# A change to a kernel

A Trainium2 kernel in raw Bass. Each change is traced through the code before it is run; then its result is given, and at the end why.

## The inputs

From the reference program:

~~~python
D_MODEL = 1024
BATCH = 1
SEQ = 256
DEPTH = 2
D_MIX = D_MODEL
HG_HEADS = 4
HG_DK = 128
HG_DV = 128
HG_W = HG_HEADS * HG_DV
HG_CHUNK = 64
NSA_HEADS = 8
NSA_KV_HEADS = 2
NSA_DH = 64
NSA_G = NSA_HEADS // NSA_KV_HEADS
NSA_W = NSA_HEADS * NSA_DH
KV_W = NSA_KV_HEADS * NSA_DH
CMP_BLOCK = 32
CMP_STRIDE = 16
CMP_HIDDEN = 128
SLC_BLOCK = 64
SLC_TOPK = 16
SLC_Q_BLOCK = 64
WINDOW = 512
Q_BLOCK = 128
FORCE_SCORE = 1e4
ROPE_THETA = 500000.0
ROPE_DIM = NSA_DH // 4
PLE_DIM = 256
RMS_EPS = 1e-6
IN_SPLITS = (HG_W,) * 5 + (NSA_W,) + (KV_W,) * 6 + (3 * NSA_HEADS, NSA_W)
IN_COLS = 5 * HG_W + NSA_W + 6 * KV_W + 3 * NSA_HEADS + NSA_W
N_EVEN = (DEPTH + 1) // 2
N_ODD = DEPTH // 2
LRU_WIDTH = D_MODEL // 2
LRU_HEADS = 8
LRU_HEAD_DIM = LRU_WIDTH // LRU_HEADS
LRU_CONV = 4
LRU_C = 8.0
LRU_MIN_RAD = 0.9
LRU_MAX_RAD = 0.999
SC_WIDTH = D_MODEL // 2
SC_CONV = 3
EVEN_IN = 2 * LRU_WIDTH + 3 * SC_WIDTH
SGU_WIDTH = D_MODEL // 2
SGU_HEADS = 8
CHUNK = 128
FOX_HEADS = 8
def setup_inputs(seed=0):
    out = dict(first_inputs(seed))
    for name, value in second_inputs(seed + 1).items():
        if name != "x":
            out[name + "_2"] = value
    return out
def setup_inputs(seed=0):
    import zlib
    import numpy as np
    out = dict(_drawn_inputs(seed))
    spreads = {}
    factors = {'hgrn_onorm_g': 4.602,
     'nsa_qnorm_g': 8.0,
     'nsa_knorm_g': 8.0,
     'cmp_pe': 4.902,
     'ple_norm_g': 5.378,
     'lru_ba_2': 8.0,
     'lru_bx_2': 5.257,
     'sgu_norm_2': 5.59,
     'fox_bf_2': 4.945,
     'sgu_b_2': 2.892}
    for name, (base, spread) in spreads.items():
        noise = np.random.default_rng([zlib.crc32(name.encode()), seed]).standard_normal(out[name].shape)
        drawn = base * np.exp(spread * noise) if base else spread * noise
        out[name] = __import__('jax').numpy.asarray(drawn.astype(out[name].dtype))
    for name, factor in factors.items():
        out[name] = (out[name] * factor).astype(out[name].dtype)
    return out
~~~

## The kernel

This version passes the check below. Parts that the changes do not touch are left out, as marked.

~~~python
from contextlib import ExitStack
import numpy as np
import concourse.bass as bass
from concourse import mybir
P = 128
T = 256
NT = T // P
D = 1024
ND = D // P
DEPTH = 2
HALF = 512
NH4 = HALF // P
IN1 = 4376
PLE = 256
FF = 2816
NFF = FF // P
# ... lines 17 to 111 left out
    def put(key, src, c0, n, split=True):
# ... lines 113 to 128 left out
LOADS, LOAD_NO, SPLIT_NO = panel_plan()
# ... lines 130 to 133 left out
SPLIT_KEYS = list(SPLIT_NO)
def build(nc, a, out):
    fills = {}
    bank_fills = [0] * 8
    with ExitStack() as ctx:
        def sb(name, cols, dt=F32):
            return ctx.enter_context(nc.sbuf_tensor(name, [P, cols], dt))
        sems = {}
        def sem(name):
            if name not in sems:
                sems[name] = ctx.enter_context(nc.semaphore(name))
            return sems[name]
        PS = ctx.enter_context(nc.psum_tensor("ps", [P, 4096], F32))
        ps = [PS[:, 512 * b:512 * (b + 1)] for b in range(8)]
# ... lines 148 to 169 left out
        VC = sb("vectors", NVT * P)
# ... lines 171 to 175 left out
        SPC = sb("lru_rate", 40)
# ... lines 177 to 196 left out
        UK = sb("k_rope_terms", 1024)
        KZ = sb("k_padded", 2048)
# ... lines 199 to 203 left out
        SS = sb("small", 256)
# ... lines 205 to 253 left out
        FINAL, OUT, TS = UK[:, :], KZ, SS[:, 0:8]
# ... lines 255 to 257 left out
        def full(eng, name):
            b, k = fills[name]
            eng.wait_ge(psum_full[b], k + 1)
# ... lines 261 to 265 left out
        def bank(name):
            return ps[fills[name][0]]
# ... lines 268 to 270 left out
        for name, rows in VEC_ROWS:
# ... lines 272 to 276 left out
            while done_rows < rows:
                at = VEC_AT[name] + done_rows
                n = min(rows - done_rows, P - at % P)
                for c0 in ((0, 64) if wide64 else (0,)):
                    vec_dmas.append((at // P, at % P, n, c0, c0 + (64 if wide64 else P),
# ... lines 282 to 327 left out
        taps_ready, first_back_done = sem("ffn_first_taps_ready"), sem("ffn_second_taps_done")
        silu_ready, act_ready = sem("ffn_silu_ready"), sem("ffn_hidden_ready")
        down_done, half_done = sem("ffn_down_done"), sem("half_by_token_done")
# ... lines 331 to 337 stand in the diff
        ones, head_ones = const("ones"), const("head_ones")
        ffn_base = {}
        gains = {2 * l: ("norm_g", 8 * l) for l in range(DEPTH)}
# ... lines 341 to 350 left out
        up_halves = [PS[:, 1024 * h:1024 * (h + 1)].rearrange("p (j s t) -> p j s t", j=2, s=2) for h in range(2)]
# ... lines 352 to 360 left out
        def _(pe):
# ... lines 362 to 377 left out
            def freed(key, when, place):
                panel_free[key] = when
                while next_split[0] < len(SPLIT_KEYS):
# ... lines 381 to 385 left out
                    if loaded_before not in SPLIT_NO and loaded_before not in panel_free:
                        break
                    split_from[q] = place
# ... lines 389 to 392 left out
            def split(key):
                pe.wait_ge(low_ready, SPLIT_NO[key] + 1)
            def raw_panel(key, nk=ND, n=512):
                return raw[LOAD_NO[key] % SLOTS][:, 0:nk * n].rearrange("p (k n) -> p k n", k=nk)
            def parts(key, nk=ND, n=256):
                s = SPLIT_NO[key] % SLOTS
# ... lines 399 to 403 left out
            def chunk(dst, w, col, mixed=None, normed=None):
                for k in range(ND):
                    if mixed is not None:
                        pe.wait_ge(y_ready, 4 * mixed + k // 2 + 1)
                    if normed is not None:
                        pe.wait_ge(xn_ready, 8 * normed + k + 1)
# ... lines 410 to 423 left out
            def two_chunks(name, b, key, mixed=None, normed=None):
                begin(name, b)
                split(key)
                for j in range(2):
                    ins = chunk(ps[b][:, j * T:(j + 1) * T], parts(key), j * P, mixed if j == 0 else None,
                                normed if j == 0 else None)
                done(name, ins)
                release(key)
            def first_two(names, b, keys, nidx, sum_bank=0, sum_at=None):
                x = [(uh[k], ul[k]) if nidx in gains else (xh3[:, k, :], xl3[:, k, :]) for k in range(ND)]
                for i in range(2):
                    if names:
                        begin(names[i], b[i])
                    split(keys[i])
                    for k in range(ND):
# ... lines 439 to 444 left out
                        for j in range(2):
                            ins = product3(ps[b[i]][:, j * T:(j + 1) * T],
                                           [t[:, k, j * P:(j + 1) * P] for t in parts(keys[i])],
                                           x[k], k == 0 and j == 0, True, skip_group_check=True)
                    if names:
                        done(names[i], ins)
# ... lines 451 to 457 stand in the diff
                    split(key)
                    if normed:
                        pe.wait_ge(xn_ready, NKH * (h + 1))
                    for n in range(NT):
# ... lines 462 to 467 stand in the diff
                        freed(key, (half_done, halves[0]), len(order_of) - 1)
                        if between:
                            between()
                release(keys[1])
# ... lines 472 to 540 left out
            def scores(tag, u, q, keys, forget=None):
# ... lines 542 to 544 left out
                for n in range(NT):
                    w, c = (n + 1) * P, n * P
                    for r in range(2):
                        h = slice(64 * r, 64 * r + 64)
                        pe.matmul(ps[b[r]][:, c:c + w], q[h, n * P:(n + 1) * P], keys[h, r, 0:w],
# ... lines 550 to 563 left out
            def masks(tag, j):
                for r in range(2):
                    begin(f"{tag}W{r}_{j}", 2 + r)
                    begin(f"{tag}D{r}_{j}", 4 + r)
# ... lines 568 to 571 left out
            def scores_of_kinds(tag, j, q, keys):
                for n, w, b, name in ((1, T, 2, "W"), (0, P, 4, "D")):
                    for r in range(2):
                        h = slice(64 * r, 64 * r + 64)
                        ins = pe.matmul(ps[b + r][:, 0:2 * w].rearrange("p (k s) -> p k s", k=2),
                                        q[h, n * P:(n + 1) * P], keys[h, :, r, 0:w], start=False, stop=True,
# ... lines 578 to 621 left out
            for l in range(DEPTH):
# ... lines 623 to 625 left out
                else:
                    first_two([f"hf{g}_{l}" for g in range(2)], (1, 2), [(f"hf{g}", l) for g in range(2)], nidx,
                              0, (1, 1))
                    for g in range(2):
                        two_chunks(f"hq{g}_{l}", 3 + g, (f"hq{g}", l), normed=nidx if g == 0 else None)
                tokens([f"hi{n}_{l}" for n in range(NT)], 5, [(f"hi{h}", l) for h in range(2)], normed=l == 0)
# ... lines 632 to 663 left out
                def gate_chunk():
                    if not gate_chunks:
                        return
                    name, g, j = gate_chunks.pop(0)
                    key = (f"{name}{g}", l)
                    b = 6 if key[0] == "hgo0" else 0
                    if j == 0:
                        begin(f"{name}{g}_{l}", b)
                        split(key)
                    ins = chunk(ps[b][:, j * T:(j + 1) * T], parts(key), j * P)
                    if j == 1:
                        done(f"{name}{g}_{l}", ins)
                        release(key)
                        todo(("copy", f"{name}{g}"))
# ... lines 678 to 700 left out
                tokens([f"vv{n}_{l}" for n in range(NT)], 5, [(f"vv{h}", l) for h in range(2)], VV,
# ... lines 702 to 712 left out
                    ins = pe.matmul(ps[3][:, kv * 32:(kv + 1) * 32], HP[:, kv * P:(kv + 1) * P],
                                    const("sum_of_four"), start=True, stop=True)
# ... lines 715 to 724 stand in the diff
                product(f"vc_{l}", 3, 64, HIDV[:, :], W2[:, P:P + 64])
                todo(("cmp_kv",))
                gate_chunk()
# ... lines 728 to 738 left out
                gate_chunk()
# ... lines 740 to 756 left out
                gate_chunk()
# ... lines 758 to 771 left out
                gate_chunk()
# ... lines 773 to 783 left out
                gate_chunk()
# ... lines 785 to 818 left out
                def turned(u):
                    turn(f"n{l}", u, pidx + u)
                    todo(("turned", u))
                gate_chunk()
                todo(("normalise", 0))
                todo(("normalise", 1))
                masks(f"n{l}", 1)
                pair_scores(1)
                turned(0)
                gate_chunk()
                turned(1)
                todo(("normalise", 2))
                todo(("mix", 0))
                todo(("normalise", 3))
                gate_chunk()
# ... lines 834 to 837 left out
                turned(2)
                todo(("mixed_high", 0))
                gate_chunk()
                turned(3)
                todo(("normalise", 4))
                todo(("mixed_low", 0))
                todo(("mix", 1))
                todo(("normalise", 5))
                todo(("mixed_high", 1))
                todo(("mixed_low", 1))
                gate_chunk()
# ... lines 849 to 856 left out
                turned(4)
                output_rows(0, range(0, 4))
                turned(5)
                todo(("normalise", 6))
# ... lines 861 to 897 left out
            for l in range(DEPTH):
                L = DEPTH + l
                todo = noting(L)
                if l == 0:
                    def panels(*names):
                        for name, b in names:
                            for g in range(2):
                                two_chunks(f"{name}{g}", b + g, (f"{name}{g}", L),
                                           normed=nidx if (name, g) == ("ga", 0) else None)
                    first_two(["xa0", "xa1"], (1, 2), [("xa0", L), ("xa1", L)], nidx, 0, (1, 1))
# ... lines 908 to 920 left out
                else:
                    first_two(["fq0", "fq1"], (1, 2), [("fq0", L), ("fq1", L)], nidx, 0, (1, 2))
                    for g in range(2):
                        two_chunks(f"fk{g}", 3 + g, (f"fk{g}", L), normed=nidx if g == 0 else None)
                    landed(("ff", L))
# ... lines 926 to 931 left out
                    release(("ff", L))
                    tokens(["zg0", "zg1"], 0, [("zg0", L), ("zg1", L)])
# ... lines 934 to 943 left out
                    for g in range(2):
                        two_chunks(f"zu{g}", 5 + g, (f"zu{g}", L))
# ... lines 946 to 952 left out
                    def pair_scores(p):
# ... lines 954 to 962 left out
                        for n, w, b, name in ((1, T, 2, "W"), (0, P, 4, "D")):
# ... lines 964 to 987 left out
                    def weigh(u):
                        b = 1 + u // 2
                        if u == 0:
                            drained(pe, "fv1")
# ... lines 992 to 999 left out
                    def output_rows(g, ks):
                        key, b = (f"wo{g}", L), out_banks[g]
# ... lines 1002 to 1004 left out
                        for j in range(2):
                            for k in ks:
                                pe.wait_ge(y_ready, 4 * L + k // 2 + 1)
# ... lines 1008 to 1013 left out
                    def turned(u):
                        turn("f", u, pidx + u)
                        todo(("turned", u))
                    def first_value_half():
# ... lines 1018 to 1020 left out
                        todo(("normalise", 1))
                        mix_tokens(1)
                        pair_scores(1)
# ... lines 1024 to 1033 stand in the diff
                    turned(2)
                    todo(("normalise", 3))
                    output_rows(1, range(0, 4))
                    turned(3)
# ... lines 1038 to 1046 left out
                    normed_last[nidx] = "fv1"
                nidx += 1
                if l == 0:
                    output(f"wm_{l}_", L)
# ... lines 1051 to 1053 left out
                q0 = SPLIT_NO[("gate", l, 0)]
# ... lines 1055 to 1077 left out
                def residual_by_token():
                    for n in range(NT):
                        for h in range(2):
                            b = 4 + 2 * n + h
                            begin(f"res{n}{h}", b)
# ... lines 1083 to 1085 left out
                def down_by_token(par, w, close):
                    for n in range(NT):
                        t = slice(n * P, (n + 1) * P)
                        for h in range(2):
# ... lines 1090 to 1093 left out
                            if close:
                                done(f"res{n}{h}", ins)
# ... lines 1096 to 1173 left out
        def _(act):
# ... lines 1175 to 1179 left out
            def f(dst, src, func, **kw):
                return nc.scalar.activation(dst, src, func, **kw)
# ... lines 1182 to 1192 left out
            def split_high(place, most=len(SPLIT_KEYS)):
                while next_high[0] < most:
                    q = next_high[0]
                    key = SPLIT_KEYS[q]
                    if q >= SLOTS and split_from.get(q, 1 << 30) > place or len(key) == 3 and \
                            key not in (("gate", key[1], 0), ("value", key[1], 0)):
                        break
                    n = LOAD_NO[key]
                    high_part(n, q % SLOTS, panel_size(n), panel_free[SPLIT_KEYS[q - SLOTS]] if q >= SLOTS else None)
                    high_from[q] = place
                    next_high[0] += 1
# ... lines 1204 to 1219 left out
            def unscaled_high(nidx, g):
                for c in (2 * g, 2 * g + 1):
                    f(uh[c], h3[:, c, :], ACT.Identity, scale=vec(gains[nidx][0], gains[nidx][1] + c)).then_inc(uh_ready, 1)
# ... lines 1223 to 1236 left out
            def norm(nidx):
                full(act, f"ms{nidx}")
                f(RINV[:, :], bank(f"ms{nidx}")[:, 0:T], ACT.Ln, bias=EPSC[:, 0:1],
                  scale=1.0 / D).then_inc(free(f"ms{nidx}"), 1)
                drained(act, f"ms{nidx}")
                f(RINV[:, :], RINV[:, :], ACT.Exp, scale=-0.5).then_inc(rinv_ready, 1)
                if nidx < 4 * DEPTH:
                    input_high(nidx)
            def head_rinv(names, dst, width, n):
                for j, name in enumerate(names):
                    full(act, name)
                    w = n // len(names)
                    f(dst[:, j * w:(j + 1) * w], bank(name)[:, 0:w], ACT.Ln, bias=EPSC[:, 0:1],
                      scale=1.0 / width).then_inc(free(name), 1)
                drained(act, names[-1])
                return f(dst, dst, ACT.Exp, scale=-0.5)
            def exps(tag, u, pidx):
                bb = pidx % 2
                act.wait_ge(nmax_ready, 4 * DEPTH + u + 1)
                act.wait_ge(*turned[pidx - 2])
# ... lines 1257 to 1283 left out
            tile, r, n, c0, c1, src = gain_dma
            act.dma_start(vrows[r:r + n, tile, c0:c1], src).then_inc(gain_rows_landed, 16)
            turned = {}
# ... lines 1287 to 1289 left out
            for g in range(4):
                full(act, f"x{g}")
                for c in (2 * g, 2 * g + 1):
                    f(first_uh[c], bank(f"x{g}")[:, (c % 2) * T:(c % 2 + 1) * T], ACT.Identity,
                      scale=vec("norm_g", c)).then_inc(uh_ready, 1)
# ... lines 1295 to 1317 left out
            f(RINV[:, :], bank("ms0")[:, 0:T], ACT.Ln, bias=EPSC[:, 0:1], scale=1.0 / D).then_inc(free("ms0"), 1)
            drained(act, "ms0")
            f(RINV[:, :], RINV[:, :], ACT.Exp, scale=-0.5).then_inc(rinv_ready, 1)
# ... lines 1321 to 1325 left out
            for l in range(DEPTH):
# ... lines 1327 to 1353 left out
                for place, step, *arg in agenda[l]:
                    if step == "copy" and arg[0] in tanh_dest:
# ... lines 1356 to 1361 left out
                        f(tanh_dest[arg[0]], dest[arg[0]], ACT.Tanh, scale=0.5).then_inc(gate_tanh_ready, 1)
# ... lines 1363 to 1382 left out
                    elif step == "gates":
                        for n in range(NT):
# ... lines 1385 to 1387 left out
                            f(gates[:, n, :], bank(name)[:, 2 * P:VV], ACT.Exp, scale=-1.0).then_inc(free(name), 1)
# ... lines 1389 to 1395 left out
                    elif step == "hidden":
                        full(act, f"hid_{l}")
                        f(SS[:, 0:64], bank(f"hid_{l}")[:, 0:64], ACT.Exp, scale=-1.0).then_inc(hid_exp_ready, 1)
# ... lines 1399 to 1441 left out
                    elif step == "gate_tanh":
                        drained(act, f"hgo0_{l}")
                        drained(act, f"hgo1_{l}")
                        f(SG[:, :], SG[:, :], ACT.Tanh, scale=0.5).then_inc(sig_ready, 1)
# ... lines 1446 to 1453 left out
                    if not parts_out and (not in_units or step == "turned" and arg[0] % 2 == 1):
                        split_high(place, len(SPLIT_KEYS) if kv_in else SPLIT_NO[("hz1" if kk_in else "hgo0", l)])
# ... lines 1456 to 1466 left out
                for g in range(4):
                    name = f"pg{g}_{l}"
                    s = slice(g * 512, (g + 1) * 512)
                    full(act, name)
# ... lines 1471 to 1476 left out
            for l in range(DEPTH):
                if l == 0:
# ... lines 1479 to 1483 left out
                    def first_tap(c, src, dst, w, bias):
                        return f(dst, src, ACT.Identity, scale=w, bias=bias)
# ... lines 1486 to 1493 left out
                    for g in range(2):
                        full(act, f"ga{g}")
# ... lines 1496 to 1498 left out
                    for name, dst, bias in (("lr", HZ, "lru_ba_2"), ("li", NZ, "lru_bx_2")):
                        for g in range(2):
                            full(act, f"{name}{g}")
# ... lines 1502 to 1508 left out
                    for c in range(4):
                        ins = f(QR[:, c * T:(c + 1) * T], HZ[:, c * T:(c + 1) * T], ACT.Tanh,
                                scale=SPC[:, 4 + c:5 + c])
                    ins.then_inc(act_part, 1)
                    for c in range(4):
                        ins = f(QN[:, c * T:(c + 1) * T], HZ[:, c * T:(c + 1) * T], ACT.Exp, scale=SPC[:, c:c + 1])
# ... lines 1515 to 1521 left out
                    for g in range(2):
                        full(act, f"vb{g}")
# ... lines 1524 to 1530 left out
                    full(act, "bp0")
                    split_after("bp0")
                    full(act, "bp1")
                    mixed_high(DEPTH, ["bp0", "bp1"], (2, 3))
                    split_after("bp1")
                else:
# ... lines 1537 to 1548 left out
                    for g in range(2):
                        full(act, f"fk{g}")
# ... lines 1551 to 1558 left out
                    for place, step, *arg in agenda[DEPTH + l]:
                        if step == "scores":
                            if arg[0] == 0:
                                for k in range(2):
                                    exps_of_kind("f", 0, k, 8)
                        elif step == "turned":
                            turned_copies("f", arg[0], pidx + arg[0])
                            if arg[0] < 2:
                                exps_of_kind("f", 1, arg[0], 8 + 1)
                        elif step == "sg1":
                            mixed_high(DEPTH + l, None, (0, 1))
                        elif step == "zg":
                            for n in range(NT):
                                full(act, f"zg{n}")
# ... lines 1573 to 1576 left out
                        elif step == "fv":
                            copy_out("fv0", vh[:, 0, :], bank("fv0")[:, :])
                            copy_out("fv1", vh[:, 1, :], bank("fv1")[:, :])
                        elif step == "fo":
                            mixed_high(DEPTH + l, ["fo0", "fo1"], (2 + arg[0],))
                        elif step == "zg_norm":
                            log_exp()
                            act.wait_ge(dve_part, 4)
                            link(f(NT16[:, :], NT16[:, :], ACT.Ln, bias=EPSC[:, 0:1], scale=1.0 / 64))
                            f(NT16[:, :], NT16[:, :], ACT.Exp, scale=-0.5).then_inc(act_part, 1)
                        elif step == "zu":
                            g = arg[0]
# ... lines 1589 to 1595 stand in the diff
                    drained(act, f"wm_{l}_{g}")
                squares(nidx, output_drained, lambda g: split_after(f"wm_{l}_{g}"))
                split_after(f"wm_{l}_3")
                up0 = ffn_base[l]
                w0, b0 = VEC_AT["ffn_conv_w_2"] + l * 3 * 2 * NFF, VEC_AT["ffn_conv_b_2"] + l * 2 * NFF
                n0, q0 = LOAD_NO[("gate", l, 0)], SPLIT_NO[("gate", l, 0)]
# ... lines 1602 to 1607 left out
                def taps(par, i, half, src):
                    for j in range(2):
                        c = 2 * half + j
                        m = i * 4 + (2 * par + j + half * NFF)
                        ins = f(glu[par][:, c, :], src[:, j, :], ACT.Identity,
                                scale=VC[:, bass.ds(m + (w0 + 2 * 2 * NFF), 1)],
# ... lines 1614 to 1638 left out
                def last_round(i):
# ... lines 1640 to 1650 left out
                    split_high(order_of[f"ffn_up{l}"], min(q0 + 3 * FF_ROUNDS + 1, len(SPLIT_KEYS)))
# ... lines 1652 to 1671 left out
            log_exp()
            for n in range(NT):
                for h in range(2):
# ... lines 1675 to 1688 stand in the diff
            steps = [0]
            V = nc.vector
            def step(ins):
# ... lines 1692 to 1700 left out
            def normed(nidx, gain, g0):
                dve.wait_ge(rinv_ready, nidx + 1)
                if nidx > 0:
                    full(dve, normed_last[nidx - 1])
# ... lines 1705 to 1726 left out
            def scale_out(name, dst, factor=None):
                full(dve, name)
# ... lines 1729 to 1739 left out
            def split_low(place, most=len(SPLIT_KEYS)):
                while next_low[0] < most and next_low[0] in high_from and high_from[next_low[0]] <= place:
                    q = next_low[0]
                    n = LOAD_NO[SPLIT_KEYS[q]]
                    low_part(n, q % SLOTS, q + 1, panel_size(n))
                    next_low[0] += 1
            def split_after(name):
                split_low(order_of[name])
            def row_max(tag, u, pidx):
                bb = pidx % 2
                for r in range(2):
                    full(dve, f"{tag}S{r}_{u}")
                b = fills[f"{tag}S0_{u}"][0]
                both = PS[:, 512 * b:512 * (b + 2)].rearrange("p (r s) -> p r s", r=2)
# ... lines 1754 to 1757 left out
            def row_max_of_kinds(tag, j):
                for n, name in ((1, "W"), (0, "D")):
                    for r in range(2):
                        full(dve, f"{tag}{name}{r}_{j}")
                    b, w = fills[f"{tag}{name}0_{j}"][0], (n + 1) * P
                    both = PS[:, 512 * b:512 * (b + 2)].rearrange("p (r s) -> p r s", r=2)[:, :, 0:2 * w]
# ... lines 1764 to 1766 left out
            def normalise(tag, u, pidx, gate=None):
# ... lines 1768 to 1792 left out
            def add_quarter(name, g):
                full(dve, name)
# ... lines 1795 to 1824 left out
            def add_down(nidx):
                place = order_of["ffn_up0"]
# ... lines 1827 to 1918 left out
            for l in range(DEPTH):
                if l > 0:
                    split_after(f"pg3_{l - 1}")
                    normed(2 * l, "norm_g", 8 * l)
# ... lines 1923 to 1936 left out
                def level(n, g):
                    name = f"lv{n}_{g}_{l}"
                    full(dve, name)
# ... lines 1940 to 1981 left out
                for place, kind, *arg in agenda[l]:
                    if kind == "level":
                        level(*arg)
                        if arg == [0, 1]:
                            split_low(place)
# ... lines 1987 to 2002 left out
                    elif kind == "gates":
                        split_low(place)
# ... lines 2005 to 2008 left out
                    elif kind == "q_norm":
# ... lines 2010 to 2012 left out
                        for tab, terms in (("cos", QR[:, :]), ("sin", UW[:, 1024:2048])):
                            ins = V.tensor_tensor(v3(terms, 4), v3(QN, 4),
# ... lines 2015 to 2021 stand in the diff
                            step(V.scalar_tensor_tensor(KN[:, s], KN[:, s], vec("nsa_knorm_g", 3 * l + 1 + j),
                                                        UK[:, 512 + j * T:512 + (j + 1) * T], ALU.mult, ALU.mult))
# ... lines 2024 to 2029 left out
                    elif kind == "hidden":
                        split_low(place, SPLIT_NO[("hgo1", l)] + 1)
# ... lines 2032 to 2035 left out
                                        ALU.mult).then_inc(free(f"hid_{l}"), 1)
                        drained(dve, f"hid_{l}")
# ... lines 2038 to 2043 stand in the diff
                                        bank(f"vc_{l}")[:, 0:64].unsqueeze(1).to_broadcast([P, 8, 64]),
                                        ALU.mult).then_inc(free(f"vc_{l}"), 1)
# ... lines 2046 to 2057 left out
                    elif kind == "cmp_softmax":
                        name = f"cs_{l}"
                        full(dve, name)
# ... lines 2061 to 2082 left out
                    elif kind == "scores":
                        row_max_of_kinds(f"n{l}", arg[0])
                    elif kind == "normalise":
                        u = arg[0]
                        g0 = 8 * (u % 2 + 1) + 2 * (u // 2)
                        normalise(f"n{l}", u, 8 * l + u, gates[:, :, g0:g0 + 2])
                    elif kind == "on_half":
                        name = f"on0_{l}"
                        full(dve, name)
                        V.scalar_tensor_tensor(Y[:, 1024:1536], bank(name)[:, :], 0.5, NZ[:, 0:512],
                                               ALU.mult, ALU.mult).then_inc(free(name), 1)
                    elif kind == "mix":
                        s = slice(arg[0] * 512, (arg[0] + 1) * 512)
                        dve.wait_ge(gate_tanh_ready, 4 * l + arg[0] + 1)
# ... lines 2097 to 2101 left out
                    elif kind == "nsa_gate":
                        s = slice(arg[0] * 512, (arg[0] + 1) * 512)
                        dve.wait_ge(gate_tanh_ready, 4 * l + arg[0] + 3)
                        link(V.scalar_tensor_tensor(NZ[:, s], VH[:, s], 1.0, NZ[:, s], ALU.add, ALU.mult))
                    elif kind == "mixed_low":
                        mixed_low(l, arg[0])
                    elif kind == "on":
                        name = f"on1_{l}"
                        full(dve, name)
# ... lines 2111 to 2115 left out
                    if (kind, *arg) == ("copy", "hgo0"):
                        split_low(place, SPLIT_NO[("hgo1", l)] + 1)
                    elif kind == "k_square":
                        split_low(place, SPLIT_NO[("hgo0", l)])
                    elif kind not in ("level", "k_pad") and (kind, *arg) != ("copy", "hz0") and not parts_out and (
                            not in_units or kind == "scores" and arg[0] < 3 or (kind, *arg) in (("mixed_low", 2), ("normalise", 7))):
                        split_low(place)
                add_out(f"wo_{l}_", "", 2 * l + 1)
                normed(2 * l + 1, "ple_norm_g", 8 * l)
# ... lines 2125 to 2144 left out
            for l in range(DEPTH):
                if l == 0:
                    split_after(f"pg3_{DEPTH - 1}")
                    normed(nidx, "mix0_norm_2", 0)
# ... lines 2149 to 2179 left out
                    for c in range(4):
# ... lines 2181 to 2183 left out
                        if c == 1:
                            full(dve, "cp0")
# ... lines 2186 to 2191 left out
                    for g in range(2):
                        full(dve, f"cp{g}")
                        split_after(f"cp{g}")
                    for g in range(2):
                        drained(dve, f"cp{g}")
                        full(dve, f"vb{g}")
# ... lines 2198 to 2208 left out
                    for g in range(2):
                        full(dve, f"bp{g}")
# ... lines 2211 to 2217 left out
                else:
                    split_after("down3_0")
                    normed(nidx, "mix1_norm_2", 0)
# ... lines 2221 to 2236 left out
                    full(dve, "fl")
# ... lines 2238 to 2255 left out
                    in_first = False
                    for place, kind, *arg in agenda[DEPTH + l]:
                        if kind == "scores":
                            row_max_of_kinds("f", arg[0])
                            if arg[0] == 0:
# ... lines 2261 to 2268 left out
                        elif kind == "normalise":
                            normalise("f", arg[0], 8 * DEPTH + arg[0])
# ... lines 2271 to 2274 left out
                        elif kind == "wt":
                            for g in range(2):
                                full(dve, f"wt{g}")
# ... lines 2278 to 2281 left out
                        elif kind in ("sg0", "sg1"):
                            g = int(kind[2])
                            full(dve, kind)
# ... lines 2285 to 2300 left out
                        elif kind == "fo":
                            g = arg[0]
                            full(dve, f"fo{g}")
                            V.tensor_copy(Y[:, 1024 + g * 512:1024 + (g + 1) * 512],
                                          bank(f"fo{g}")[:, :]).then_inc(free(f"fo{g}"), 1)
# ... lines 2306 to 2312 stand in the diff
                    add_out(f"wm_{l}_", "", nidx)
                else:
                    add_odd_output(nidx)
                split_after(f"wm_{l}_3")
                w0 = VEC_AT["ffn_conv_w_2"] + l * 3 * 2 * NFF
                n0, q0, up0 = LOAD_NO[("gate", l, 0)], SPLIT_NO[("gate", l, 0)], ffn_base[l]
# ... lines 2319 to 2321 left out
                normed(nidx, "ffn_norm_2", 8 * l)
# ... lines 2323 to 2401 left out
                next_low[0] = q0 + 3 * FF_ROUNDS
                if l < DEPTH - 1:
                    add_down(nidx)
# ... lines 2405 to 2419 stand in the diff
                pool.dma_start(vrows[r:r + n, tile, c0:c1], src).then_inc(pool_vec_landed, 16)
            half_rows = [(h + a, h + 8 - a) for h in (0, 64) for a in (0, 8)]
            for l in range(DEPTH):
# ... lines 2423 to 2429 left out
        def _(sp):
            def slot_empty(n):
                if n >= SLOTS:
                    key = LOADS[n - SLOTS][0]
                    if key in SPLIT_NO:
                        sp.wait_ge(low_ready, SPLIT_NO[key] + 1)
                    else:
                        sp.wait_ge(*panel_free[key])
            def load_panel(n):
                (name, l, *r), src, c0, cols = LOADS[n]
# ... lines 2440 to 2442 left out
                if src == "cmp_w1":
                    w, c0 = w[c0], 0
                elif src in ("gate", "value"):
                    c0 = r[0] * T + (FF if src == "value" else 0)
                elif src == "down":
                    w, c0, cols = w[r[0] * T:(r[0] + 1) * T], 0, D
                nk = w.shape[0] // P
                parts = [(c0, cols)] if len(LOADS[n][0]) == 3 else pieces(name, c0, cols)
# ... lines 2451 to 2455 left out
                for c, m in parts:
                    sp.dma_start(dst[:, :, at:at + m],
# ... lines 2458 to 2461 left out
            for h in range(2):
                sp.dma_start(xt[:, :, HALF * h:HALF * (h + 1)], xsrc[:, :, HALF * h:HALF * (h + 1)]).then_inc(x_landed[h], 16)
                c0 = LOADS[0][2]
                sp.dma_start(v3(RAW, SLOTS * ND)[:, NKH * h:NKH * (h + 1), :],
                             first[:, NKH * h:NKH * (h + 1), c0:c0 + T]).then_inc((half_landed, panel_landed[0])[h], 16)
            load_panel(1)
            load_panel(2)
            for tile, r, n, c0, c1, src in vec_dmas[1::2]:
                sp.dma_start(vrows[r:r + n, tile, c0:c1], src).then_inc(vec_landed, 16)
            load_panel(3)
            load_panel(4)
            sp.dma_start(CN[:, 2 * P:], a["const_table"][:, 2 * P:]).then_inc(const_landed, 16)
            sp.dma_start(ptok.rearrange("p (l n) d -> p l n d", l=DEPTH),
                         a["p"][:, 0].rearrange("l (n p) d -> p l n d", p=P)).then_inc(p_landed, 16)
            sp.dma_start(LM[:, :], a["mask_table"]).then_inc(masks_landed, 16)
            sp.dma_start(BF[0:8, 0:1], a["fox_bf_2"].rearrange("a h -> h a")).then_inc(bias_landed, 16)
            def ffn(l):
                n0, q0 = LOAD_NO[("gate", l, 0)], SPLIT_NO[("gate", l, 0)]
                def round_loads(par, i):
                    for kind in range(3):
                        n = n0 + 3 * par + 2 + kind
                        sp.wait_ge(low_ready, 6 * i + (q0 + 3 * par + kind))
# ... lines 2484 to 2490 left out
                        sp.dma_start(dst, src).then_inc(panel_landed[n % SLOTS], 16)
                for n in range(n0 + 2, n0 + 8):
                    load_panel(n)
                with sp.Fori(1, FF_ROUNDS // 2) as i:
# ... lines 2495 to 2497 left out
            for n, (key, *_) in enumerate(LOADS):
# ... lines 2499 to 2501 left out
                if name == "cmp0":
                    if l > 0:
                        b, k = fills[f"vc_{l - 1}"]
                        sp.wait_ge(psum_full[b], k + 1)
                    for c0, kv in ((0, 0), (64, 0), (P, 1)):
                        sp.dma_start(W2[:, c0:c0 + 64], a["cmp_w2"][l, kv]).then_inc(w2_landed, 16)
                if name == "ga1":
                    sp.wait_ge(bd_zeroed, 1)
                    for at, w in ((0, "lru_wa_2"), (512, "lru_wx_2")):
                        src = a[w][0].rearrange("(c r) i j -> r i c j", r=2)
                        for r in range(2):
                            dst = PB[64 * r:64 * r + 64, at:at + 512].rearrange("p (c m) -> p c m", c=4)
                            sp.dma_start(dst[:, :, 64 * r:64 * r + 64], src[r]).then_inc(bd_landed, 16)
                if name == "fk0":
                    sp.dma_start(FINAL, a["final_norm_2"].unsqueeze(0).to_broadcast([P, D])).then_inc(gain_landed, 16)
                    sp.dma_start(PT[:, 0:1024].rearrange("p (h s) -> p h s", h=8),
                                 a["sgu_w_2"][0].rearrange("h t s -> t h s")).then_inc(sgu_landed, 16)
                    for h in range(8):
                        r, c = h % 2, h // 2
                        sp.dma_start(AC[64 * r:64 * r + 64, c * P:(c + 1) * P],
                                     a["sgu_b_2"][0, h:h + 1, :].to_broadcast([64, P])).then_inc(bt_landed, 16)
# ... lines 2523 to 2529 stand in the diff
        "mix0_w_out_2", "mix1_norm_2", "mix1_w_in_2", "sgu_norm_2", "sgu_w_2", "sgu_b_2", "fox_bf_2",
        "mix1_w_out_2", "ffn_norm_2", "ffn_up_2", "ffn_conv_w_2", "ffn_conv_b_2", "ffn_down_2", "final_norm_2"]
def kernel(**inputs):
# ... lines 2533 to 2541 left out
    out = nc.dram_tensor("out", (1, T, D), F32, kind="ExternalOutput").ap()
# ... lines 2543 to 2545 left out
~~~

## The check

Each version is built for the chip and then run in the instruction-level simulator with its race detector on. The run must end, and the outputs must be finite and agree with the reference within bounds. A version can fail by a data race, a semaphore race, a deadlock, NaN or inf, wrong values, a read of memory that it has not written, or a refusal by the build. The simulator fills memory that was never written with NaN and refuses most reads of bytes that still belong to an earlier tile. The race detector takes semaphore waits and drains, with what follows from them, as order. Queue order serves between TensorE's matmuls and transposes, except in the row-tile case below; on another engine it does not order a compute instruction's write after an earlier compute instruction's read, whatever the distance. It also counts as data races, when nothing orders them, two engines on one PSUM bank and 32-partition quadrant, reads included; two matmuls from different row tiles of one tiling mode into one bank and quadrant; and two Pool instructions in which different Q7 cores both read or both write the same 16 partitions, the cores being counted from each operand's start partition. A wait on an engine's compute instruction covers its earlier compute instructions. Most reads of SBUF or PSUM bytes last written under another tensor's name are refused, padding included.

## Change 1, to the kernel above

~~~diff
--- before.py
+++ after.py
@@ -331,7 +331,8 @@
         out_stored = sem("out_stored")
         gain_landed, token_out = sem("final_gain_landed"), sem("out_by_token_ready")
         token_squares, token_squares_added = sem("out_squares_ready"), sem("out_squares_added")
-        token_rinv = sem("out_rinv_ready")
+        token_rinv, token_half = sem("out_rinv_ready"), sem("out_half_squared")
+        token_gained, token_scaled = sem("out_half_by_gain"), sem("out_half_scaled")
         dve_step, act_step = sem("vector_step"), sem("scalar_step")
         BF = sb("forget_bias", 1)
         glu = [v3(t, 4) for t in (SG, HZ)]
@@ -451,7 +452,7 @@
                         release(keys[i])
                     else:
                         ins.then_inc(psum_full[b[i]], 1)
-            def tokens(names, b, keys, cols=HALF, between=None, normed=False):
+            def tokens(names, b, keys, cols=HALF, between=None, normed=False, amid=None):
                 for n in range(NT):
                     begin(names[n], b + n)
                 for h, key in enumerate(keys):
@@ -462,6 +463,8 @@
                         ins = by_token(ps[b + n][:, 0:cols], parts(key, NKH, cols), n, h)
                         if h == 1:
                             done(names[n], ins)
+                            if n == 0 and amid:
+                                amid()
                     if h == 0:
                         ins.then_inc(half_done, 1)
                         halves[0] += 1
@@ -715,10 +718,10 @@
                 done(f"hid_{l}", ins)
                 todo(("hidden",))
                 gate_chunk()
+                gate_chunk()
                 some(2)
                 todo(("k_norm",))
                 todo(("q_norm",))
-                gate_chunk()
                 pe.wait_ge(w2_landed, 48 * (l + 1))
                 pe.wait_ge(hidden_ready, l + 1)
                 product(f"kc_{l}", 5, 32, W2[:, 0:P], HID[:, 0:32])
@@ -1024,10 +1027,12 @@
                         turned(0)
                     pair_scores(0)
                     todo(("normalise", 0))
-                    tokens(["fv0", "fv1"], 0, [("fv0", L), ("fv1", L)], between=first_value_half)
+                    def second_value_half():
+                        turned(1)
+                        todo(("normalise", 2))
+                    tokens(["fv0", "fv1"], 0, [("fv0", L), ("fv1", L)], between=first_value_half,
+                           amid=second_value_half)
                     todo(("fv",))
-                    turned(1)
-                    todo(("normalise", 2))
                     output_rows(0, range(0, 4))
                     weigh(0)
                     weigh(1)
@@ -1589,7 +1594,8 @@
                             full(act, f"zu{g}")
                             f(SG[:, g * 512:(g + 1) * 512], bank(f"zu{g}")[:, :],
                               ACT.Gelu_apprx_tanh).then_inc(free(f"zu{g}"), 1)
-                        split_high(place)
+                        if (step, *arg) != ("turned", 1):
+                            split_high(place)
                 def output_drained(g):
                     if l == 1 and g < 3:
                         split_after(f"wm_{l}_{g}")
@@ -1675,14 +1681,17 @@
                     full(act, f"res{n}{h}")
                     ins = f(KQ[:, h * 512:(h + 1) * 512], bank(f"res{n}{h}")[:, :], ACT.Square,
                             accum_out=TS[:, 2 * n + h:2 * n + h + 1])
-                ins.then_inc(token_squares, 1)
+                    ins.then_inc((token_half, token_squares)[h], 1)
                 act.wait_ge(token_squares_added, n + 1)
                 link(f(TS[:, 4 + n:5 + n], TS[:, 4 + n:5 + n], ACT.Ln, bias=EPSC[:, 0:1], scale=1.0 / D))
                 f(TS[:, 4 + n:5 + n], TS[:, 4 + n:5 + n], ACT.Exp, scale=-0.5).then_inc(token_rinv, 1)
             act.wait_ge(token_out, 1)
             act.dma_start(out[0, 0:P, :], OUT[:, 0:D]).then_inc(out_stored, 16)
-            act.wait_ge(token_out, 3)
-            act.dma_start(out[0, P:2 * P, HALF:D], OUT[:, D + HALF:2 * D]).then_inc(out_stored, 16)
+            act.wait_ge(token_rinv, NT)
+            act.wait_ge(token_gained, 1)
+            f(OUT[:, D:D + HALF], OUT[:, D:D + HALF], ACT.Identity, scale=TS[:, 5:6]).then_inc(token_scaled, 1)
+            act.wait_ge(token_scaled, 1)
+            act.dma_start(out[0, P:2 * P, 0:HALF], OUT[:, D:D + HALF]).then_inc(out_stored, 16)
             act.wait_ge(out_stored, 16 * 3)
         @block.vector
         def _(dve):
@@ -2015,7 +2024,6 @@
                                                   const(tab).unsqueeze(1).to_broadcast([P, 4, T]), ALU.mult)
                         ins.then_inc(rope_ready, 1)
                     elif kind == "k_norm":
-                        split_low(place, SPLIT_NO[("hz0", l)] + 1)
                         dve.wait_ge(k_rinv_ready, l + 1)
                         for j in range(2):
                             s = slice(j * T, (j + 1) * T)
@@ -2038,6 +2046,7 @@
                         V.tensor_copy(HIDV[:, :].rearrange("p (g r c) -> p g r c", g=2, r=4),
                                       HID[:, 32:64].rearrange("p (g c) -> p g c", g=2).unsqueeze(2)
                                       .to_broadcast([P, 2, 4, 16])).then_inc(hidden_ready, 1)
+                        split_low(place, SPLIT_NO[("hz0", l)] + 1)
                     elif kind == "cmp_kv":
                         full(dve, f"vc_{l}")
                         V.tensor_tensor(v3(VCB, 8), const("head16").unsqueeze(2).to_broadcast([P, 8, 64]),
@@ -2306,7 +2315,7 @@
                             mixed_low(DEPTH + l, 2 + g)
                         if (kind, *arg) != ("turned", 0):
                             in_first = (kind, *arg) == ("zu", 1) or in_first and (kind, *arg) != ("scores", 1)
-                        if not in_first:
+                        if not in_first and (kind, *arg) != ("turned", 1):
                             split_low(place)
                 nidx += 1
                 if l == 0:
@@ -2405,15 +2414,17 @@
             dve.wait_ge(gain_landed, 16)
             for n in range(NT):
                 b = fills[f"res{n}0"][0]
+                if n == 1:
+                    dve.wait_ge(token_half, NT)
+                    V.tensor_tensor(OUT[:, D:D + HALF], bank(f"res{n}0")[:, :], FINAL[:, 0:HALF],
+                                    ALU.mult).then_inc(token_gained, 1)
                 dve.wait_ge(token_squares, n + 1)
                 V.tensor_tensor(TS[:, 4 + n:5 + n], TS[:, 2 * n:2 * n + 1], TS[:, 2 * n + 1:2 * n + 2],
                                 ALU.add).then_inc(token_squares_added, 1)
                 dve.wait_ge(token_rinv, n + 1)
-                for h in range(2) if n == 1 else range(1):
-                    w = HALF if n == 1 else D
-                    V.scalar_tensor_tensor(OUT[:, n * D + h * w:n * D + (h + 1) * w],
-                                           PS[:, 512 * b + h * w:512 * b + (h + 1) * w], TS[:, 4 + n:5 + n],
-                                           FINAL[:, h * w:(h + 1) * w], ALU.mult, ALU.mult).then_inc(token_out, 1)
+                c0 = HALF * n
+                V.scalar_tensor_tensor(OUT[:, n * D + c0:(n + 1) * D], PS[:, 512 * b + c0:512 * b + D],
+                                       TS[:, 4 + n:5 + n], FINAL[:, c0:D], ALU.mult, ALU.mult).then_inc(token_out, 1)
         @block.gpsimd
         def _(pool):
             for tile, r, n, c0, c1, src in vec_dmas[0::2]:
@@ -2523,7 +2534,7 @@
                 if name == "value" and r == [0]:
                     ffn(l)
             sp.wait_ge(token_out, 2)
-            sp.dma_start(out[0, P:2 * P, 0:HALF], OUT[:, D:D + HALF]).then_inc(out_stored, 16)
+            sp.dma_start(out[0, P:2 * P, HALF:D], OUT[:, D + HALF:2 * D]).then_inc(out_stored, 16)
 _INS = ["x", "p", "norm_g", "w_in", "hgrn_lb", "hgrn_onorm_g", "nsa_qnorm_g", "nsa_knorm_g", "cmp_pe", "cmp_w1",
         "cmp_w2", "w_out", "ple_norm_g", "w_pg", "w_pp", "mix0_norm_2", "mix0_w_in_2", "lru_conv_w_2",
         "lru_conv_b_2", "lru_wa_2", "lru_ba_2", "lru_wx_2", "lru_bx_2", "lru_lambda_2", "sconv_w_2", "sconv_b_2",
~~~

### Trace

1. Hunks, in order.
 - Semaphores `token_half`, `token_gained` and `token_scaled` are created.
 - `tokens` gains `amid`, called after `done(names[0])` in half h=1.
 - Layer code: a `gate_chunk()` moves from after `("q_norm",)` to before `some(2)`.
 - Second-block layer 1: `turned(1)` and `("normalise", 2)` move from after `("fv",)` into `amid`, between the last matmuls of fv0 (bank 0) and the h=1 matmuls of fv1 (bank 1).
 - ACT skips `split_high` at `("turned", 1)`, and DVE skips `split_low` there.
 - ACT tail: one increment per square, and the last-half scaling moves to ACT on OUT[:, 1024:1536].
 - DVE: `split_low(..., hz0 + 1)` moves from the start of `k_norm` to the end of `hidden`.
 - DVE tail: `tensor_tensor` of bank res10 by FINAL; the later product covers the remaining half.
 - SP stores the other half.

2. Tail, squares. `begin(f"res{n}{h}", b)` uses b = 4+2n+h, so res00, res01, res10 and res11 lie in banks 4, 5, 6 and 7.
 ACT runs n=0,h=0 and `token_half` becomes 1; n=0,h=1 and `token_squares` becomes 1. It then waits for `token_squares_added` 1, runs Ln and Exp, and `token_rinv` becomes 1.
 For n=1,h=0 `token_half` becomes 2, and for h=1 `token_squares` becomes 2. One engine alone increments each, and each wait asks for the running total.

3. Tail, DVE n=0. It waits for `token_squares` 1, which covers the earlier square too, so TS[0] and TS[1] are both written. It adds them into TS[4] and waits for `token_rinv` 1.
 With c0 = 0 it writes OUT[:, 0:1024] from PS[:, 2048:3072], banks 4 and 5. Meanwhile ACT squares banks 6 and 7, so there is no shared bank. `token_out` becomes 1.

4. Tail, DVE n=1. Does the early read of bank 6 meet ACT on that bank? `dve.wait_ge(token_half, NT)` asks for 2, which is the square of res10. ACT's next PSUM read is res11 in bank 7.
 PE's write of bank 6 precedes ACT's `full(act, "res10")`, so it precedes the DVE read as well. The operands are one PSUM input, one SBUF input and a float32 SBUF output, which is within the one-PSUM-input limit that the Trainium skill's PSUM page gives for VectorE.
 FINAL was waited for through `gain_landed`. `token_gained` becomes 1.

5. DVE then adds TS[2]+TS[3] into TS[5] after `token_squares` 2, and waits for `token_rinv` 2. With c0 = 512 it writes OUT[:, 1536:2048] from PS[:, 3584:4096], which is bank 7, by FINAL[:, 512:1024]. The widths are 512 on all sides. `token_out` ends at 2.

6. ACT end. It waits for `token_out` 1 and stores rows 0 to 127 from OUT[:, 0:1024]. Is TS[5] final before it is the scale? `act.wait_ge(token_rinv, NT)` closes the same-engine read after write.
 Is OUT[:, 1024:1536] written? `token_gained` 1 says so. The in-place Identity uses the same indices for input and output, and its scale is a [P, 1] operand.
 The DMA then waits for `token_scaled` 1. The DMA reads and DVE's last write (1536:2048) are disjoint.

7. Stores: rows 0-127 whole, rows 128-255 columns 0:512 from ACT, columns 512:1024 from SP after `token_out` 2. Each adds 16, total 48, and ACT waits for 16 * 3. No old wait for `token_out` 3 remains: SP's wait is 2 and ACT's is 1.
 The value is (x*g)*rinv instead of (x*rinv)*g, a rounding difference only.

8. Could the new OUT write come too early against old users of KZ? It moves only from after the res11 square to after the res10 square; both follow DVE's n=0 write of the same tensor, which follows the final down products of res00 and res01. KZ is not read by the intervening ACT squares, which write KQ.

9. `amid`. In h=1, n=0 ends fv0 with `done`, then `turned(1)` runs. The fv1 group in bank 1 is open, with its h=0 part already in. Would a transpose clear its bits? The Trainium skill's PSUM page says a first matmul clears only its own bank and quadrants.
 `turn`'s bank is left out. `turned(0)` already runs inside `between`, where banks 0 and 1 are both begun; the bank of the odd transpose is not printed. `weigh` later takes bank 1 for u=0, after `drained(pe, "fv1")`.

10. Can `turned(1)` block for ever? It needs DVE's `normalise` 1, noted inside `first_value_half` before it, and ACT's exponentials noted at scores 0. Neither waits for fv0 or fv1: the ACT step `fv` now comes after `turned` 1 in the agenda.
 ACT at turned 1 copies, then runs `exps_of_kind("f", 1, 1, 9)`, whose maxima come from `("scores", 1)`, also earlier. Then `fv` waits for fv0 and fv1; PE reaches fv1 without needing any later ACT step, since `split(key)` for fv1 was passed before n=0.

11. Places of splits. The fv1 panel is released after the loop, so its `split_from` place is after fv1 is done, above the place of turned 1 and normalise 2. ACT cannot try that slot at normalise 2.
 The fv0 panel was freed by `half_done`, already incremented before `between`. The skip at turned 1 only defers to the next step, normalise 2, on both engines. `high_from` is compared with DVE's own place, and that step has the same place on both.

12. The readers of vh: `weigh(0)` waits for `drained(pe, "fv1")`, which follows both the turned copies and the fv0 copy on ACT. Moving the copies later leaves this order standing.

13. `gate_chunk` pair. The second chunk may need `split(key)` of hgo1 or hz0 before `some(2)`. With `low_ready` for hz0 coming from DVE at `k_norm`, PE would have issued nothing between; now DVE does it at the end of `hidden`, already noted before both chunks. `hidden` waits for hid (done) and ACT's `hid_exp_ready`, neither behind the chunks.

14. Does `split_low` at hidden reach hz0? It needs `high_from <= place` of hidden. ACT's highs are limited by `hz1` when `kk_in`; the setting of that flag and the list of chunks are left out. If the high came at a later place, a generic `split_low(place)` after k_norm or a copy still could run unless `parts_out` or `in_units` stops it. This cannot be settled from the printed lines.
 If the moved chunk is a j=1 chunk, its copy is noted before k_norm, an order that blocks nothing, since its bank is already complete.

15. Does the earlier low part overwrite anything of `hidden`? It follows the HIDV copy. The old call ran before k_norm's arithmetic too, so only work noted by `some(2)` lies between. No overlap is printed.

16. Weighing. The tail closes by counts. The riskiest new access is DVE's read of bank 6 and write of OUT[:, 1024:1536] before the whole square; `dve.wait_ge(token_half, NT)` closes it, and `act.wait_ge(token_gained, 1)` closes ACT's rescale. The remaining exposure is a hang from the hz0 split at hidden or the unseen bank of the moved transpose. The forecast is a pass.

Verdict before the run: it passes the check (chance of passing: 79 in 100).

### Result

The version passed the check.

## Why change 1 passed

A near version failed with a data race:

~~~text
PsumBankConflict: PSUM bank conflict (core 0): DVE READ(ps) and the earlier Activation READ(ps) both use PSUM bank 6, partitions 0-31, and nothing orders them: the earlier instruction is Activation instruction #804 and engine DVE is only synchronized with Activation instructions through #803.
Prior Instruction I-8271 : ACT Activation wait:S[psum_full6]>=42 out=[dt.float32@forget_key_set+1024:[[2048, 128], [1, 512]], dt.float32@small_set+2:[[256, 128], [1, 1]]] in=[dt.float32@ps_set+3072:[[4096, 128], [1, 512]], 0, 1, 0] func=ActivationFunctionType.Square 
[cut]
~~~

From that version to this one:

~~~diff
--- before.py
+++ after.py
@@ -332,5 +332,6 @@
         gain_landed, token_out = sem("final_gain_landed"), sem("out_by_token_ready")
         token_squares, token_squares_added = sem("out_squares_ready"), sem("out_squares_added")
-        token_rinv, token_gained, token_scaled = sem("out_rinv_ready"), sem("out_half_by_gain"), sem("out_half_scaled")
+        token_rinv, token_half = sem("out_rinv_ready"), sem("out_half_squared")
+        token_gained, token_scaled = sem("out_half_by_gain"), sem("out_half_scaled")
         dve_step, act_step = sem("vector_step"), sem("scalar_step")
         BF = sb("forget_bias", 1)
@@ -1681,5 +1682,5 @@
                     ins = f(KQ[:, h * 512:(h + 1) * 512], bank(f"res{n}{h}")[:, :], ACT.Square,
                             accum_out=TS[:, 2 * n + h:2 * n + h + 1])
-                ins.then_inc(token_squares, 1)
+                    ins.then_inc((token_half, token_squares)[h], 1)
                 act.wait_ge(token_squares_added, n + 1)
                 link(f(TS[:, 4 + n:5 + n], TS[:, 4 + n:5 + n], ACT.Ln, bias=EPSC[:, 0:1], scale=1.0 / D))
@@ -1689,5 +1690,5 @@
             act.wait_ge(token_rinv, NT)
             act.wait_ge(token_gained, 1)
-            f(OUT[:, D:D + HALF], OUT[:, D:D + HALF], ACT.Copy, scale=TS[:, 5:6]).then_inc(token_scaled, 1)
+            f(OUT[:, D:D + HALF], OUT[:, D:D + HALF], ACT.Identity, scale=TS[:, 5:6]).then_inc(token_scaled, 1)
             act.wait_ge(token_scaled, 1)
             act.dma_start(out[0, P:2 * P, 0:HALF], OUT[:, D:D + HALF]).then_inc(out_stored, 16)
@@ -2415,5 +2416,5 @@
                 b = fills[f"res{n}0"][0]
                 if n == 1:
-                    full(dve, f"res{n}0")
+                    dve.wait_ge(token_half, NT)
                     V.tensor_tensor(OUT[:, D:D + HALF], bank(f"res{n}0")[:, :], FINAL[:, 0:HALF],
                                     ALU.mult).then_inc(token_gained, 1)
~~~

The easiest place to break is the Vector engine's new early product for n = 1, which reads `bank("res10")`, PSUM bank 6, while the Scalar engine is still squaring. In this version `ins.then_inc((token_half, token_squares)[h], 1)` signals each half's square, and `dve.wait_ge(token_half, NT)` asks for 2. That value is reached only when the square of res10 has completed; the Scalar engine's next PSUM read is res11 in another bank.

The near version had `full(dve, f"res{n}0")` there. That wait covers only the TensorE write, so both engines could read bank 6 at once. Its message says so: DVE READ(ps) against Activation instruction #804, I-8271, a Square of `ps_set+3072` (512 * 6), with DVE synchronized only through #803. The rule, that two reads of one bank and 32-partition quadrant by different engines must be ordered, stands in the Trainium skill's PSUM page and in the message.

In the kernel before the change, the Vector engine read banks 6 and 7 only after `token_squares` 2 and `token_rinv` 2, so both squares were complete. The other new operand, `TS[:, 5:6]` as a scale, is kept fresh by `act.wait_ge(token_rinv, NT)`, and the in-place result by `act.wait_ge(token_scaled, 1)` before its store.

On a chip. No chip run of this version is shown, and a pass in the simulator leaves that open.

The trace in hindsight. The forecast was right. Step 4 decided it: `token_half` 2 is the completed square of res10, and the next Scalar read lies in bank 7. Steps 2, 5, 6 and 7 recount correctly: banks 4 to 7, `token_out` ending at 2, three stores for 48. Step 15 is false in one clause: between `hidden` and `k_norm` lies not only the work noted by `some(2)`, since the `gate_chunk()` calls printed there note a `("copy", ...)` step whenever they run a j=1 chunk, as step 14 itself allows. The forecast does not turn on it, and no other step is contradicted by the printed lines. Steps 9, 13 and 14 rested on left-out lines: the transpose's bank, the list of gate chunks, and the flags that limit the splits. Steps 8, 10, 11 and 12 also lean on unseen bodies. The pass settles, for the simulator, the doubts about a hang at the hz0 split and about the moved transpose's bank; it does not show which unseen line closes them.

To carry over. When a PSUM read is moved earlier on one engine, check that it waits for the other engine's completed read of the same bank and quadrant, and not only for the matmul that filled it.
